# A change to a kernel

A Trainium2 kernel in raw Bass. Each change is traced through the code before it is run; then its result is given, and at the end why.

## The inputs

From the reference program:

~~~python
D_MODEL = 1024
BATCH = 1
SEQ = 1024
DEPTH = 2
CHUNK = 64
N_META = 16
HEAD_DIM = 64
N_GROUPS = 4
GROUP_W = D_MODEL // N_GROUPS
MIX_W = N_GROUPS * GROUP_W
CONV_K = 3
SWA_HEADS = GROUP_W // HEAD_DIM
SWA_KV_HEADS = SWA_HEADS // 2
SWA_GQA = SWA_HEADS // SWA_KV_HEADS
SWA_WINDOW = 128
SWA_WIN_CHUNKS = SWA_WINDOW // CHUNK
ROPE_THETA = 500000.0
ROPE_DIMS = HEAD_DIM // 4
RET_HEADS = GROUP_W // HEAD_DIM
RET_THETA = 10000.0
RET_EPS = 1e-6
RWKV_HEADS = GROUP_W // HEAD_DIM
DECAY_LORA = 32
A_LORA = 32
V_LORA = 32
G_LORA = 64
RWKV_GN_EPS = 64e-5
D_FF = 256 * round(8 * D_MODEL / 3 / 256)
LN_EPS = 1e-5
ALPHA = (2 * DEPTH) ** 0.25
BETA = (8 * DEPTH) ** -0.25
CONV_P = 3 * GROUP_W
SWA_P = SWA_HEADS * HEAD_DIM + 2 * SWA_KV_HEADS * HEAD_DIM
RET_P = 4 * GROUP_W
RWKV_SIZES = (GROUP_W, GROUP_W, GROUP_W, DECAY_LORA, A_LORA, G_LORA)
RWKV_P = sum(RWKV_SIZES)
IN_SIZES = (CONV_P, SWA_P, RET_P, RWKV_P)
IN_P = sum(IN_SIZES)
~~~

The reference program's inputs, by name, type and shape:

~~~text
x: float32 [1, 1024, 1024]
meta_tokens: float32 [16, 1024]
ln_in_g: float32 [1024]
ln_in_b: float32 [1024]
w_in: float32 [2, 1024, 3200]
conv_w: float32 [2, 3, 256]
swa_sinks: float32 [2, 4]
rwkv_mu: float32 [2, 896]
rwkv_w0: float32 [2, 256]
rwkv_w_up: float32 [2, 32, 256]
rwkv_a0: float32 [2, 256]
rwkv_a_up: float32 [2, 32, 256]
rwkv_g_up: float32 [2, 64, 256]
rwkv_k_k: float32 [2, 256]
rwkv_k_a: float32 [2, 256]
rwkv_r_k: float32 [2, 4, 64]
rwkv_gn_w: float32 [2, 256]
rwkv_gn_b: float32 [2, 256]
rwkv_v0: float32 [1, 256]
rwkv_v_down: float32 [1, 256, 32]
rwkv_v_up: float32 [1, 32, 256]
w_out: float32 [2, 1024, 1024]
ln1_g: float32 [2, 1024]
ln1_b: float32 [2, 1024]
ffn_w_up: float32 [2, 1024, 5632]
ffn_conv_w: float32 [2, 3, 5632]
ffn_w_down: float32 [2, 2816, 1024]
ln2_g: float32 [2, 1024]
ln2_b: float32 [2, 1024]
~~~

## The kernel

This version passes the check below. Parts that the changes do not touch are left out, as marked.

~~~python
from contextlib import ExitStack
import concourse.bass as bass
import numpy as np
from concourse import mybir
F32 = mybir.dt.float32
ALU = mybir.AluOpType
ACT = mybir.ActivationFunctionType
AX = mybir.AxisListType
DEPTH, D, META, SEQ = 2, 1024, 16, 1024
TOK = META + SEQ
P = 128
KD = D // P
D_FF = 2816
KF = D_FF // P
NUP = 2 * KF
HD = 64
ALPHA = (2 * DEPTH) ** 0.25
LN_EPS, RET_EPS, GN_EPS = 1e-5, 1e-6, 64e-5
DECAY_SCALE = float(np.exp(-0.5))
NEG = -1e30
SLOTS = 5
CHUNKS = [(0, META + 2 * P)] + [(META + 2 * P * c, 2 * P) for c in range(1, 4)]
NCH = len(CHUNKS)
CW = CHUNKS[0][1]
NU = DEPTH * NCH
NT = 1 + SEQ // P
TILES = [(0, META)] + [(META + P * j, P) for j in range(SEQ // P)]
def layer_of(u):
    return u // NCH
def chunk_of(u):
    return CHUNKS[u % NCH]
def span_of(u, ph):
    t0, n = chunk_of(u)
    skip = (META if ph else META - 2) if u == NCH else 0
    return t0 + skip, n - skip
def width(u, name):
    if name[:3] == "out" or name[:2] == "up":
        return span_of(u, 0)[1]
    return span_of(u, 1)[1] if name[:2] == "dn" else chunk_of(u)[1]
def tiles_of(u):
    c = u % NCH
    if c == 0:
        return [(0, 0, META), (1, META, P), (2, META + P, P)]
    return [(2 * c + 1, 0, P), (2 * c + 2, P, P)]
def nth_tile(u, j):
    return layer_of(u) * NT + j
def tiles_before(u):
    return nth_tile(u, tiles_of(u)[0][0])
IN_TILES = ["lo", "r0", "r1", "k0", "k1", "v0", "v1", "cc0", "cx0", "cb0", "cc1", "cx1", "cb1",
            "rq0", "rq1", "rk0", "rk1", "rv0", "rv1", "rg0", "rg1", "sq0", "sq1", "sk", "sv"]
N_IN = len(IN_TILES)
UNIQUE = N_IN + KD + NUP + KF
MIX_PART = ["lo", "r0", "r1", "k0", "k1", "v0", "v1"]
RET_PART = ["rq0", "rq1", "rk0", "rk1", "rv0", "rv1", "rg0", "rg1"]
CONV_PART = ["cc0", "cx0", "cb0", "cc1", "cx1", "cb1"]
SWA_PART = ["sq0", "sq1", "sk", "sv"]
def input_part(u):
    if u == 0:
        return MIX_PART + RET_PART + SWA_PART + CONV_PART
    return MIX_PART + ([] if u == 1 else RET_PART) + CONV_PART + SWA_PART
def in_order(u):
    out = []
    for name in input_part(u):
        out.append(name)
    return out
SMALL_BANK = dict(lw0=2, la0=3, lw1=5, la1=6, lg0=4, lg1=7, ss0=2, ss1=3, lt=4, lv0=5, lv1=6, bo0=2, bo1=3)
def small_order(u):
    return [name for name in SMALL_BANK if layer_of(u) or name not in ("lt", "lv0", "lv1")]
def last_small(u):
    return "lv1" if layer_of(u) else "ss1"
def small_by_vector(name):
    return name[0] == "b"
SMALL_AT, SMALL_FREED, SMALL_PREV = {}, {}, {}
# ... lines 74 to 82 left out
RWKV_START, INPUT_START, SIDE_START, ATTENTION_START = 12, 14, 20, 31
def all_blocks():
    out = [(0, name) for name in in_order(0)] + [(1, name) for name in RET_PART]
    for u in range(NU - 1):
        out += [(u, f"out{m}") for m in range(KD)]
        out += [(u + 1, name) for name in in_order(u + 1)]
        out += [(u, f"up{f}") for f in range(NUP)]
        if u == NU - 2:
            out += [(u + 1, f"out{m}") for m in range(KD)]
        out += [(u, f"dn{m}") for m in range(KD)]
    out += [(NU - 1, f"up{f}") for f in range(NUP)]
    return out + [(NU - 1, f"dn{m}") for m in range(KD)]
def nth_norm(i):
    return {2 * NU - 3: 2 * NU - 2, 2 * NU - 2: 2 * NU - 3}.get(i, i)
WARM = 22
LAST_VAR = 12
DOWN_ENDS = {(KF * m + KF - 1) // KD: m for m in range(KD)}
BLOCKS = all_blocks()
AT = {key: i for i, key in enumerate(BLOCKS)}
assert len(AT) == len(BLOCKS)
def by_vector(name):
    return name[:3] == "out" or name[:2] == "dn"
MEAN_BANK, VAR_BANK = 5, 4
FREED = []
# ... lines 107 to 123 left out
USES = all_uses()
LEVELS = 5
def levels_of(j):
    return 3 if j == 0 else LEVELS
def groups_of(u):
    tiles = tiles_of(u)
    return [tiles[:1], tiles[1:]] if u % NCH == 0 else [tiles]
def nth_group(u, i):
    return layer_of(u) * (NCH + 1) + (u % NCH + 1 if u % NCH else i)
def levels_before(group):
    return sum(levels_of(0 if g % (NCH + 1) == 0 else 1) for g in range(group))
C_SIZES = dict(ident=128, eps=3, zero=2, first_end=0, ones=128, maskML=2 * HD, lvl=LEVELS * HD,
               m2=HD, m2T=HD, i64=HD, reset=CW, mean=128, dmask=512, qdec=256, kdec=256, kdecM=256, glen=4, swmask=208, swmask1=208)
C_AT = {}
for _c, _s in C_SIZES.items():
    C_AT[_c] = sum(C_SIZES[m] for m in C_AT)
NC_COLS = sum(C_SIZES.values())
P_SIZES = dict(mu=7, w0=2, a0=2, v0=2, k_k=2, k_a=2, r_k=2, gn_w=2, gn_b=2, conv=6, ffn=3 * NUP, sink=4,
               up=256, vdown=64, vup=256, ln1=2 * KD, ln2=2 * KD)
P_AT = {}
for _c, _s in P_SIZES.items():
    P_AT[_c] = sum(P_SIZES[m] for m in P_AT)
NP_COLS = sum(P_SIZES.values())
ROW = {name: i for i, name in enumerate(
    ["lo", "r0", "r1", "k0", "k1", "v0", "v1", "q0", "q1", "b0", "b1", "lg0", "lg1", "bo0", "bo1", "pr0", "pr1",
     "rq0", "rq1", "rk0", "rk1", "rv0", "rv1", "rg0", "rg1", "qd0", "qd1", "sq0", "sq1"])}
NROW = len(ROW)
MIXED = ["lo", "r0", "r1", "k0", "k1", "v0", "v1"]
TEMP = dict(d0=0, d1=1, p0=2, p1=3, sk=4, cc1=5, cx1=6, cb1=7, cc0=8, cx0=9, cb0=10, lv0=11, lv1=12, lt=13,
            m70=14, m71=15, m60=16, m61=17, s0=18, s1=19, la0=20, la1=21, tq0=18, tq1=19, tk=20)
KPAD = META + HD
WIN = KPAD + P
def alongside(main, *sides):
    for _ in main:
        for side in sides:
            next(side, None)
def together(main, *sides):
    alongside(main, *sides)
    rest(*sides)
def rest(*sides):
    live = list(sides)
    while live:
        live = [side for side in live if next(side, "ended") != "ended"]
def advance(program, steps):
    for _ in range(steps):
        next(program, None)
def chain(*programs):
    for program in programs:
        yield from program
def until_attention(u):
    for _ in range(ATTENTION_START - SIDE_START - 11 if u == 0 else 0):
        yield
def late(steps, program):
    for _ in range(steps):
        yield
    yield from program
def build(nc, x, meta, weights, params, ln_in, ln_rows, consts, tables, out):
    with ExitStack() as ctx:
        def sb(name, cols):
            return ctx.enter_context(nc.sbuf_tensor(name, [P, cols], F32))
# ... lines 184 to 203 left out
        YW = sb("YW", 768)
        SC = sb("SC", 4 * WIN)[:, :].rearrange("p (h s) -> p h s", h=4)
# ... lines 206 to 209 left out
        par = sb("par", DEPTH * NP_COLS)
        small = sb("small", 300)
        ln_in_sb = sb("ln_in_cols", 2 * KD)
        BK = wset[:, 0:1024].rearrange("p (i t m k) -> p i t m k", i=2, t=2, m=2)
        X = wset[:, 1024:2048].rearrange("p (i h k) -> p i h k", i=2, h=4)
        S1 = wset[:, 2048:3072].rearrange("p (i h m s) -> p i h m s", i=2, h=4, m=2)
        TT = wset[:, 3072:4096].rearrange("p (m i h s) -> p i h m s", i=2, h=4, m=2)
        Y1 = wset[:, 4096:4608]
        GT = wset[:, 4096:4352].rearrange("p (c t k) -> p c t k", c=2, t=2)
# ... lines 219 to 221 left out
        ET = wset[:, 5376:5632].rearrange("p (t s) -> p t s", t=2)
        ysq = wset[:, 0:768]
        PR = prpt[:, 0:4 * WIN].rearrange("p (h s) -> p h s", h=4)
        PT = prpt[:, 1024:2048].rearrange("p (m h s) -> p m h s", m=2, h=4)
# ... lines 226 to 229 left out
        def c(name, n=None):
            a = C_AT[name]
            return con[:, a:a + (n or C_SIZES[name])]
        def pc(u, name, i=0):
            a = layer_of(u) * NP_COLS + P_AT[name] + i
            return par[:, a:a + 1]
        def pcs(u, name):
            a = layer_of(u) * NP_COLS + P_AT[name]
            return par[:, a:a + P_SIZES[name]]
        def row(name, n, a=0):
            return rows[:, ROW[name], 2 + a:2 + a + n]
        def row2(name, n, a=0):
            return rows[:, ROW[name + "0"]:ROW[name + "0"] + 2, 2 + a:2 + a + n]
        def temp(name, n):
            return gT[:, TEMP[name], 0:n]
        def temp2(name, n):
            return gT[:, TEMP[name + "0"]:TEMP[name + "0"] + 2, 0:n]
        ident = c("ident")
        eps_ln, eps_ret, eps_gn = (con[:, C_AT["eps"] + i:C_AT["eps"] + i + 1] for i in range(3))
        psum = ctx.enter_context(nc.psum_tensor("psum", [P, 8, 512], F32))
        def bank(b):
            return psum[:, b, :]
        R0, R1, R2, R3, BX, BY = 2, 3, 4, 5, 6, 7
        at = [0]
        def small_cols(n):
            at[0] += n
            return small[:, at[0] - n:at[0]]
        bn3, mv3, sd3, rstd3 = ([small_cols(n) for _ in range(3)] for n in (12, 2, 1, 1))
        PCp = small_cols(36).rearrange("p (t c) -> p t c", t=2)
        ws1, ws2, ws3 = (small_cols(12) for _ in range(3))
        bn_end, mv_end = small_cols(96).rearrange("p (i s) -> p i s", i=2), small_cols(4).rearrange("p (i s) -> p i s", i=2)
        sd_end, rstd_end, warm = small_cols(2), small_cols(2), small_cols(1)
        mx, nm, rsum, es, den, rden, sk4 = (small_cols(4) for _ in range(7))
        def sem(name):
            return ctx.enter_context(nc.semaphore(name))
        S = {name: sem(name) for name in (
            "blk", "evA", "evV", "small", "smallA", "smallV", "down_k", "mixed", "halo7", "lo_act", "kx", "ksq", "rkp", "cum", "dexp",
            "conv", "vec", "r_turn", "a_turn", "k_turn", "r_rope", "r_qd", "a_rope", "fconv", "g_silu", "glu",
            "dm_sum", "n_mean", "n_mean_out", "n_var", "n_var_out", "ln_cent", "ln_sq", "ln_sqs", "ln_rstd", "ln_norm", "ln_hT",
            "w_tr", "w_trc", "w_s1", "w_s2", "w_mask1", "w_mask2", "w_t0", "w_unit", "w_pool", "w_y1", "w_y1m", "w_tt",
            "w_ttc", "w_lkv", "w_lkvc", "w_au", "w_auc", "w_get", "w_gt1", "w_gts", "w_ets", "w_fc", "w_z", "w_znew",
            "w_y", "w_yc", "w_cent", "w_sq", "w_ssq", "w_sd", "w_norm", "w_yT", "w_yTc", "w_mix",
            "r_tr", "r_kc", "r_vc", "r_sc", "r_sm", "r_state", "r_o", "r_oc", "r_ssq", "r_sd", "r_mix",
            "a_kept", "a_window", "a_vt", "a_vtc", "a_sc", "a_scm", "a_max", "a_exp", "a_es", "a_pn", "a_pt", "a_ptc",
            "a_oT", "a_mix",
            "in_first", "in_ident", "in_con", "in_par", "in_bn", "in_mv", "in_sd", "in_rstd", "in_norm", "in_T", "in_hT", "in_hT_v", "init",
            "tab_loaded", "end_rows", "end_tok", "end_stats", "end_mv", "end_sd", "end_cent", "end_tile", "end_T", "end_a", "end_v")}
        s_slot = [sem(f"slot{i}_loaded") for i in range(SLOTS)]
        s_x = [sem(f"in_x{j}") for j in range(NT)]
        s_out = [sem(f"out_done{i}") for i in range(2)]
        block = ctx.enter_context(nc.Block())
        def input_rows(j):
            if j == 0:
                return wset[:META, 0:D].rearrange("p (k d) -> p k d", k=KD)
            return hT[:, :, TILES[j][0]:TILES[j][0] + P]
        def load_input(j, eng):
            src = x[0, P * (j - 1):P * j, :] if j else meta
            eng.dma_start(input_rows(j), src.rearrange("s (k d) -> s k d", k=KD)).then_inc(s_x[j], 16)
        def later_inputs(u, input_tile):
            return [input_tile(j) for j, _, _ in tiles_of(u + 2)] if u + 2 < NCH else []
        def turned(a, b):
            return [(a[32 * g:32 * g + 32], b[32 * (g ^ 1):32 * (g ^ 1) + 32]) for g in range(4)]
        def freed_sem(i):
            return S["evV" if by_vector(BLOCKS[i][1]) else "evA"]
        def chunks_in(n):
            return [(cc, min(n, HD), slice(HD * cc, HD * cc + min(n, HD))) for cc in range(max(n // HD, 1))]
        def part(l, h):
            return (h // 2, h % 2) if l % 2 else (h % 2, h // 2)
        def exchanged(l, h):
            return 0 < l < LEVELS and part(l, h)[0] == 1
        def part_at(l, i, h):
            return HD * (2 * i + part(l, h)[1])
        def y1_at(ng, l, i, h):
            if ng == 2 and l:
                return 256 * part(l, h)[0] + part_at(l, i, h)
            return 256 * i + HD * h
        def znew_before(nth):
            return sum(1 if i % NT == 0 else 2 for i in range(nth))
        def end_bank(i, m):
            return bank(R0 + 2 * i + m // 4)[:, (m % 4) * P:(m % 4 + 1) * P]
        def last_tiles():
            return [(u, j, off) for u in range(NU - NCH, NU) for j, off, n in tiles_of(u) if j]
        @block.sync
        def _(sp):
            def turn_retention(u):
                n, r = chunk_of(u)[1], ROW["rq0"]
                sp.wait_ge(S["r_rope"], 4 * u)
                sp.wait_ge(S["evA"], FREED[AT[u, "rk1"]])
                for dst, src in turned(raw[:, 0:4, 0:n], rows[:, r:r + 4, 2:2 + n]):
                    sp.dma_start(dst, src).then_inc(S["r_turn"], 16)
            def turn_attention(u):
                n, r, t = chunk_of(u)[1], ROW["sq0"], TEMP["tq0"]
                sp.wait_ge(S["smallV"], SMALL_FREED[u, "bo1"])
                sp.wait_ge(S["evA"], FREED[AT[u, "sq1"]])
                for dst, src in turned(gT[:, t:t + 2, 0:n], rows[:, r:r + 2, 2:2 + n]):
                    sp.dma_start(dst, src).then_inc(S["a_turn"], 16)
            def turn_key(u):
                n = chunk_of(u)[1]
                sp.wait_ge(S["evA"], FREED[AT[u, "sk"]])
                for dst, src in turned(temp("tk", n), temp("sk", n)):
                    sp.dma_start(dst, src).then_inc(S["k_turn"], 16)
# ... lines 331 to 336 left out
            for i, (l, which, u, name, q) in enumerate(USES):
# ... lines 338 to 352 left out
                if i == 2:
                    sp.dma_start(con[:, first:], consts[:, first:]).then_inc(S["in_con"], 16)
                if name == ("rg1" if u == 1 else "lo"):
                    t0, n = chunk_of(u)
                    if u:
# ... lines 358 to 389 left out
            def store(u):
                for i, (uu, j, off) in enumerate(last_tiles()):
                    if uu == u:
                        if u == NU - 1:
                            g.wait_ge(S["end_tile"], j - NT + 3)
                        else:
                            g.wait_ge(S["end_a"], i + 1)
                            g.wait_ge(S["end_v"], i + 1)
                        g.dma_start(out[0, P * (j - 1):P * j, :], obuf[:, i % 2, :]).then_inc(s_out[i % 2], 16)
# ... lines 399 to 408 left out
        def _(a):
            act = a.activation
            def evac(u, name, dst, func=ACT.Copy, bias=None, parts=P):
                i, n = AT[u, name], width(u, name)
                a.wait_ge(S["blk"], i + 1)
                kw = {} if bias is None else dict(bias=bias[:parts])
                act(dst[:parts], psum[:parts, i % 2, :n], func, **kw).then_inc(S["evA"], 1)
            def input_tile(j):
                t0, n = TILES[j]
# ... lines 418 to 430 left out
            def ln_squares(i):
                t0, n = span_of(i // 2, i % 2)
                for m in range(KD):
                    a.wait_ge(S["ln_cent"], KD * nth_norm(i) + m + 1)
                    if m >= 3:
                        a.wait_ge(S["ln_sqs"], 7 * nth_norm(i) + max(m - 3, 1))
                    act(sqb[:, m % 3, :n], hT[:, m, t0:t0 + n], ACT.Square).then_inc(S["ln_sq"], 1)
                    yield
            def ln_root(i):
                n = span_of(i // 2, i % 2)[1]
                a.wait_ge(S["n_var"], nth_norm(i) + 1)
                act(rstdT[:, :n], bank(VAR_BANK)[:, :n], ACT.Sqrt, bias=eps_ln).then_inc(S["n_var_out"], 1)
            def ln_affine(i):
                u, ph = divmod(i, 2)
                t0, n = span_of(u, ph)
                gb = pcs(u, "ln2" if ph else "ln1")
                for m in range(KD):
                    a.wait_ge(S["ln_norm"], KD * nth_norm(i) + m + 1)
                    act(hT[:, m, t0:t0 + n], hT[:, m, t0:t0 + n], ACT.Identity, bias=gb[:, KD + m:KD + m + 1],
                        scale=gb[:, m:m + 1]).then_inc(S["ln_hT"], 1)
            def small(u, name, dst, func=ACT.Copy, bias=None, parts=P):
                n = chunk_of(u)[1]
                a.wait_ge(S["small"], SMALL_AT[u, name] + 1)
                kw = {} if bias is None else dict(bias=bias[:parts])
                act(dst[:parts], psum[:parts, SMALL_BANK[name], :n], func, **kw).then_inc(S["smallA"], 1)
            def project(u):
                n, l = chunk_of(u)[1], layer_of(u)
                squares = ln_squares(2 * (u - 1)) if u else iter(())
                def feature(name):
                    i = AT[u, name]
                    a.wait_ge(S["blk"], i + 1)
                    act(last7[:, u % 2, MIXED.index(name):MIXED.index(name) + 1], psum[:, i % 2, n - 1:n], ACT.Copy)
                    act(row(name, n), psum[:, i % 2, :n], ACT.Copy).then_inc(S["evA"], 1)
                def fine():
                    return range(2 if u == 0 else 0)
# ... lines 466 to 469 left out
                for i, name in enumerate(input_part(u)):
                    if u == 0 and i >= RWKV_START:
                        yield
                    if i == 2:
                        a.wait_ge(S["mixed"], 7 * u + 1)
                        act(row("lo", n)[0:32], row("lo", n)[0:32], ACT.Tanh).then_inc(S["lo_act"], 1)
                        act(row("lo", n)[64:128], row("lo", n)[64:128], ACT.Sigmoid).then_inc(S["lo_act"], 1)
                    if u and i == 10:
                        ln_root(2 * (u - 1))
# ... lines 479 to 513 left out
            def values(u):
                n = chunk_of(u)[1]
                i, first = AT[u, "sv"], n - 2 * P
                a.wait_ge(S["a_kept"], u + 1)
                a.wait_ge(S["blk"], i + 1)
                if first:
                    act(vbuf[:, :, 0:META], psum[:, i % 2, None, 0:META].broadcast_to([P, 2, META]), ACT.Copy)
                act(vbuf[:, :, KPAD:], psum[:, i % 2, first:n].rearrange("p (b s) -> p b s", b=2), ACT.Copy).then_inc(S["evA"], 1)
            def project_retention(u):
                n = chunk_of(u)[1]
                a.wait_ge(S["r_mix"], u)
                for name in RET_PART:
                    yield
                    evac(u, name, row(name, n), ACT.Silu if name[1] == "g" else ACT.Copy)
                    yield
            def copy_parts(l, dst, col):
                src = psum[:, R0:R0 + 2, col:col + 256]
                if l % 2:
                    return act(dst.rearrange("p i (x a) s -> p x i (a s)", x=2),
                               src.rearrange("p x (i q) -> p x i q", i=2), ACT.Copy)
                return act(dst.rearrange("p i (a x) s -> p x (i a) s", x=2), src.rearrange("p x (g s) -> p x g s", s=HD), ACT.Copy)
            def heads_out(Y, i, n, even, odd):
                y = Y[:n, i * 256:(i + 1) * 256].rearrange("p (t h k) -> p t h k", t=2, h=2)
                act(y[:, :, 0], even[:n, 0:128].rearrange("p (t k) -> p t k", t=2), ACT.Copy)
                return act(y[:, :, 1], odd[:n, 0:128].rearrange("p (t k) -> p t k", t=2), ACT.Copy)
            def rwkv(u):
                for gi, group in enumerate(groups_of(u)):
# ... lines 541 to 593 left out
                    a.wait_ge(S["w_au"], g_ + 1)
                    act(Xg, psum[:n, R2:R2 + ng, :].rearrange("p i (h k) -> p (i h) k", h=4), ACT.Copy).then_inc(S["w_auc"], 1)
                    yield
                    for j, off, n in group:
# ... lines 598 to 632 left out
            def side(u):
# ... lines 634 to 646 left out
                a.wait_ge(S["r_ssq"], u + 1)
                act(rsd[:, :, :n], psum[:, BX:BX + 2, :n], ACT.Sqrt, bias=eps_ret, scale=1.0 / HD).then_inc(S["r_sd"], 1)
                yield
                yield
# ... lines 651 to 677 left out
            def finish_tiles(u):
                for i, (uu, j, off) in enumerate(last_tiles()):
                    if uu == u:
                        a.wait_ge(S["end_T"], 2 * i + 1)
                        if i >= 2:
                            a.wait_ge(s_out[i % 2], 16 * (i // 2))
                        act(obuf[:, i % 2, 0:512], bank(BX), ACT.Copy).then_inc(S["end_a"], 1)
                        yield
                        yield
            def ffn(u):
# ... lines 688 to 690 left out
                def silu(m):
                    a.wait_ge(S["fconv"], NUP * u + 2 * m + 2)
                    act(tmpG[:, m % 2, :n], tmpG[:, m % 2, :n], ACT.Silu).then_inc(S["g_silu"], 1)
                for f in range(NUP):
                    i, buf = AT[u, f"up{f}"], raw[:, f % 4, :]
                    if NUP * u + f >= 4:
                        a.wait_ge(S["fconv"], NUP * u + f - 3)
                    act(buf[:, 0:2], last2[:, (u - 1) % 2, f, :] if u % NCH else c("zero"), ACT.Copy)
                    a.wait_ge(S["blk"], i + 1)
                    act(last2[:, u % 2, f, :], psum[:, i % 2, n - 2:n], ACT.Copy)
                    act(buf[:, 2:2 + n], psum[:, i % 2, :n], ACT.Copy).then_inc(S["evA"], 1)
                    if f % 2 == 0 and f:
                        silu(f // 2 - 1)
# ... lines 704 to 741 left out
            a.wait_ge(S["end_mv"], 2)
            act(sd_end, mv_end[:, :, 1], ACT.Sqrt, bias=eps_ln).then_inc(S["end_sd"], 1)
        @block.tensor
        def _(pe):
            mm = pe.matmul
            used = [0]
            def next_slot():
                i = used[0]
                used[0] += 1
                pe.wait_ge(s_slot[i % SLOTS], 16 * (i // SLOTS + 1))
                return slots[:, i % SLOTS, :]
            def bank_free(i):
                if i >= 2:
                    pe.wait_ge(freed_sem(i - 2), FREED[i - 2])
            def transpose(dst, src, n):
                return pe.transpose(dst, src, ident[:n, :n])
            def feature(u, name, pairs, steps_after=()):
                i, n = AT[u, name], width(u, name)
                bank_free(i)
                for k, (lhsT, rhs) in enumerate(pairs):
                    ins = mm(psum[:, i % 2, :n], lhsT, rhs, start=k == 0, stop=k == len(pairs) - 1)
                    if k in steps_after:
                        yield
                ins.then_inc(S["blk"], 1)
            def dense(u, name, src, steps_after=()):
                w = next_slot()
                yield from feature(u, name, [(w[:, k * P:(k + 1) * P], src[k]) for k in range(KD)], steps_after)
            def small(u, name, pairs, parts=P):
                prev, b, n = SMALL_PREV[u, name], SMALL_BANK[name], chunk_of(u)[1]
                if u and b in (MEAN_BANK, VAR_BANK):
                    norm_banks_free()
                if prev:
                    pe.wait_ge(S["smallV" if small_by_vector(prev) else "smallA"], SMALL_FREED[u, prev])
                for k, (lhsT, rhs) in enumerate(pairs):
                    ins = mm(psum[:parts, b, :n], lhsT, rhs, start=k == 0, stop=k == len(pairs) - 1)
                ins.then_inc(S["small"], 1)
            def h_of(u):
                t0, n = chunk_of(u)
                return [hT[:, k, t0:t0 + n] for k in range(KD)]
            sums = dict(n_mean=0, n_var=0)
            def norm_banks_free():
                pe.wait_ge(S["n_mean_out"], sums["n_mean"])
                if sums["n_var"]:
                    pe.wait_ge(S["n_var_out"], sums["n_var"])
            def ln_mean(i):
                n, inst = span_of(i // 2, i % 2)[1], nth_norm(i)
                pe.wait_ge(S["dm_sum"], 7 * inst + 7)
                if inst:
                    pe.wait_ge(S["n_mean_out"], inst)
                mm(bank(MEAN_BANK)[:, :n], c("mean"), xsum[:, inst % 2, :n], start=True, stop=True).then_inc(S["n_mean"], 1)
                sums["n_mean"] += 1
            def ln_var(i):
                n, inst = span_of(i // 2, i % 2)[1], nth_norm(i)
                pe.wait_ge(S["ln_sqs"], 7 * inst + 7)
                if inst:
                    pe.wait_ge(S["n_var_out"], inst)
                mm(bank(VAR_BANK)[:, :n], c("mean"), sqsum[:, :n], start=True, stop=True).then_inc(S["n_var"], 1)
                sums["n_var"] += 1
            def input_tile(j):
                t0, n = TILES[j]
                yield
                if j >= 3:
                    yield
                pe.wait_ge(S["in_norm"], j + 1)
                if j >= 3:
                    pe.wait_ge(S["in_hT"], j)
                if j in (3, 4):
                    pe.wait_ge(S["smallA"], SMALL_FREED[0, last_small(0)])
                elif j >= 5:
                    pe.wait_ge(S["a_mix"], tiles_before((j - 1) // 2 - 1) + len(tiles_of((j - 1) // 2 - 1)))
                for k in range(KD):
                    ins = transpose(bank((R0 + 2 * j if j < 3 else BX) + k // 4)[:, (k % 4) * P:(k % 4) * P + n],
                                    input_rows(j)[:n, k, :], n)
                ins.then_inc(S["in_T"], 1)
                yield
            def project(u):
                n, h, l = chunk_of(u)[1], h_of(u), layer_of(u)
                a = l * NP_COLS
                up = par[:, a + P_AT["up"]:a + P_AT["up"] + 256]
                vdown = [par[:, a + P_AT["vdown"] + 32 * ct:a + P_AT["vdown"] + 32 * ct + P] for ct in range(2)]
                vup = par[:, a + P_AT["vup"]:a + P_AT["vup"] + 256]
                if l == 0:
                    pe.wait_ge(S["in_hT"], tiles_of(u)[-1][0] + 1)
                    if u == 0:
                        pe.wait_ge(S["in_hT_v"], 3)
                else:
                    pe.wait_ge(S["ln_hT"], KD * (2 * (u - NCH) + 2))
                for i, name in enumerate(input_part(u)):
                    if u and i == 2:
                        ln_mean(2 * (u - 1))
                    if u and i == 10:
                        pe.wait_ge(S["smallA"], SMALL_FREED[u, "lg0"])
                        ln_var(2 * (u - 1))
                    yield from dense(u, name, h, (3,) if u == 0 and i >= RWKV_START else ())
                    if i == 3:
                        pe.wait_ge(S["in_par"], 16)
                        pe.wait_ge(S["lo_act"], 2 * u + 2)
                        for ranks in ((("lw", 0, 32), ("la", 32, 32)), (("lg", 64, 64),)):
                            for ct in range(2):
                                for tag, base, rank in ranks:
                                    small(u, f"{tag}{ct}",
                                          [(up[base:base + rank, ct * P:(ct + 1) * P], row("lo", n)[base:base + rank])])
                    if i == 6:
                        pe.wait_ge(S["in_con"], 16)
                        pe.wait_ge(S["ksq"], 2 * u + 2)
                        for ct in range(2):
                            small(u, f"ss{ct}", [(c("ones"), temp(f"m6{ct}", n))])
                    if l and i == 7:
                        pe.wait_ge(S["mixed"], 7 * u + 7)
                        small(u, "lt", [(vdown[ct], row(f"v{ct}", n)) for ct in range(2)])
                    if l and i == 8:
                        pe.wait_ge(S["smallA"], SMALL_FREED[u, "lt"])
                        for ct in range(2):
                            small(u, f"lv{ct}", [(vup[:, ct * P:(ct + 1) * P], temp("lt", n))])
                    if i == 10:
                        pe.wait_ge(S["rkp"], 2 * u + 2)
                        for ct in range(2):
                            small(u, f"bo{ct}", [(c("ones"), temp(f"la{ct}", n))])
                    yield
                yield
            def project_retention(u):
                pe.wait_ge(S["in_hT"], tiles_of(u)[-1][0] + 1)
                for name in RET_PART:
                    yield from dense(u, name, h_of(u), (3,))
                    yield
            def tile_out(u, i, j, n):
                nth = nth_tile(u, j)
                if nth:
                    pe.wait_ge(S["w_znew"], znew_before(nth))
                    pe.wait_ge(S["w_yc"], nth)
                for h in range(4) if j else ():
                    ct, pb = h // 2, HD * (h % 2)
                    for cc, w, cs in chunks_in(n):
                        mm(bank(R0 + cc)[pb:pb + HD, ct * HD:(ct + 1) * HD], X[cs, i, h, 0:HD], BK[cs, i, ct, 0, pb:pb + HD],
                           start=True, stop=True)
                for ct in range(2):
                    o = P + ct * HD
                    for h in (2 * ct, 2 * ct + 1):
                        pb = HD * (h % 2)
                        for cc, w, cs in chunks_in(n):
                            mm(bank(R0 + cc)[pb:pb + HD, o:o + HD], BK[cs, i, ct, 1, pb:pb + HD], Vt[i][cs, h * HD:(h + 1) * HD],
                               start=True, stop=False)
                    for h in (2 * ct, 2 * ct + 1):
                        pb = HD * (h % 2)
                        for cc, w, cs in chunks_in(n):
                            mm(bank(R0 + cc)[pb:pb + HD, o:o + HD], BK[cs, i, ct, 0, pb:pb + HD], X[cs, i, h, HD:],
                               start=False, stop=True)
                if j:
                    for h in range(4):
                        ct, pb = h // 2, HD * (h % 2)
                        for cc, w, cs in chunks_in(n):
                            mm(bank(R0 + cc)[pb:pb + HD, 256 + ct * HD:256 + (ct + 1) * HD], X[cs, i, h, 0:HD],
                               S1[cs, i, h, 0, :], start=True, stop=True)
                def y_out(h):
                    return bank(R2 + h % 2)[:, h // 2 * HD:(h // 2 + 1) * HD]
                def to(h, cs):
                    return slice(HD - cs.start, 2 * HD - cs.start) if h % 2 and j else cs
                for ct in range(2):
                    for h in (2 * ct, 2 * ct + 1):
                        for cc, w, cs in chunks_in(n):
                            mm(y_out(h)[to(h, cs)], S2[i][cs, h, 0, :w], Vt[i][cs, h * HD:(h + 1) * HD],
                               start=h < 2, stop=False, skip_group_check=True)
                    for h in (2 * ct, 2 * ct + 1):
                        for cc, w, cs in chunks_in(n):
                            ins = mm(y_out(h)[to(h, cs)], S1[cs, i, h, 0, :w], X[cs, i, h, HD:],
                                     start=False, stop=j == 0, skip_group_check=True)
                ins.then_inc(S["w_get"], 1)
                yield
                if j:
# ... lines 911 to 914 left out
                    for cc in range(2):
                        ci = 1 + 2 * (j - 1) + cc
                        pe.wait_ge(S["w_znew"], znew_before(nth) + cc)
                        for h in range(4):
                            ct, pb = h // 2, HD * (h % 2)
                            ins = mm(bank(R0)[pb:pb + HD, ct * HD:(ct + 1) * HD], GT[pb:pb + HD, cc, ct, :],
                                     Zb[pb:pb + HD, ci % 2, ct, :], start=True, stop=True)
                        ins.then_inc(S["w_z"], 1)
                        for h in range(4):
                            ct, pb = h // 2, HD * (h % 2)
                            ins = mm(y_out(h)[to(h, slice(HD * cc, HD * cc + HD))], ET[pb:pb + HD, ct, HD * cc:HD * cc + HD],
                                     Zb[pb:pb + HD, ci % 2, ct, :], start=False, stop=True, skip_group_check=True)
                        if cc:
# ... lines 928 to 930 left out
            def rwkv(u):
                first = 1 + ROW["lo"]
                pe.wait_ge(S["smallV"], SMALL_FREED[u, "bo1"])
                if u:
                    norm_banks_free()
                for gi, group in enumerate(groups_of(u)):
                    g_, ng, n, j0 = nth_group(u, gi), len(group), group[0][2], group[0][0]
# ... lines 938 to 961 left out
                    def scores(tag, b, col, off):
                        for ct in range(2):
                            for hh in range(2):
                                for cc, w, cs in chunks_in(n):
                                    a0, pb = 2 + off + HD * cc, HD * hh
                                    dst = bank(b + hh)[:, col:col + 256].rearrange("p (t m s) -> p t m s", t=2, m=2)
                                    ins = mm(dst[cs, ct, :, :w], rows[pb:pb + HD, ROW[f"{tag}{ct}"], a0:a0 + w],
                                             rows[pb:pb + HD, first + ct:first + ct + 7:6, a0:a0 + w], start=True, stop=True)
                        return ins
                    def pairs(b, off):
                        for ct in range(2):
                            for hh in range(2):
                                for cc, w, cs in chunks_in(n):
                                    a0, pb = 2 + off + HD * cc, HD * hh
                                    ins = mm(bank(b + hh)[cs, 256 + ct * HD:256 + ct * HD + w],
                                             rows[pb:pb + HD, ROW[f"q{ct}"], a0:a0 + w],
                                             rows[pb:pb + HD, ROW[f"b{ct}"], a0:a0 + w], start=True, stop=True)
                        return ins
# ... lines 980 to 995 left out
                    def at(l, h, cs):
                        return slice(HD - cs.start, 2 * HD - cs.start) if ng == 2 and exchanged(l, h) else cs
                    def y1(l, i, h, cs):
                        a0 = y1_at(ng, l, i, h)
                        return Y1[at(l, h, cs), a0:a0 + w]
                    def to_y1(l, i, h, cs):
                        if ng == 2 and l:
                            b, a0 = R0 + part(l, h)[0], part_at(l, i, h)
                        else:
                            b, a0 = R2, 256 * i + HD * h
                        return bank(b)[at(l, h, cs), a0:a0 + w]
                    def first_product(l, i, h):
                        for _, _, cs in chunks_in(n):
                            ins = mm(to_y1(l, i, h, cs), S1[cs, i, h, 1, :w], TT[cs, i, h, 0, :w], start=True, stop=True)
                        return ins
                    def inverse(l, i, h):
                        if ng == 1:
                            b, a0 = R0, HD * h
                        elif l == 0:
                            b, a0 = R3, 256 * i + HD * h
                        else:
                            b, a0 = R0 + part(l, h)[0], P + part_at(l, i, h)
                        for _, _, cs in chunks_in(n):
                            ins = mm(bank(b)[cs, a0:a0 + w], TT[at(l, h, cs), i, h, 1, :w], y1(l, i, h, cs),
                                     start=True, stop=True)
                        return ins
                    def transposed(l, i, h):
                        if ng == 1:
                            b, a0 = R1, HD * h
                        elif l == 0 or l == levels - 1:
                            b, a0 = R0 + part(max(l, 1), h)[0], part_at(max(l, 1), i, h)
                        else:
                            b, a0 = R0 + h, HD * i
                        for _, _, cs in chunks_in(n):
                            ins = mm(bank(b)[at(l + 1, h, cs), a0:a0 + w], y1(l, i, h, cs), TT[at(l, h, cs), i, h, 1, :w],
                                     start=True, stop=True)
                        return ins
# ... lines 1033 to 1131 left out
                    def out_T(h):
                        return bank(BX)[HD * (h % 2):HD * (h % 2) + HD, h // 2 * P:h // 2 * P + n_]
# ... lines 1134 to 1186 left out
            def finish_tiles(u):
                for i, (uu, j, off) in enumerate(last_tiles()):
                    if uu == u:
                        pe.wait_ge(S["ln_hT"], KD * (nth_norm(2 * u + 1) + 1))
                        pe.wait_ge(S["a_mix"], tiles_before(min(u + 2, NU - 1)) + len(tiles_of(min(u + 2, NU - 1))))
                        if i:
# ... lines 1193 to 1201 left out
            def mixer_out(u):
# ... lines 1203 to 1209 left out
                for m in range(KD):
# ... lines 1211 to 1213 left out
                    if 0 < u < NU - 1 and m == 4:
                        ln_var(2 * u - 1)
            def up(u):
                t0, n = span_of(u, 0)
                h = [hT[:, k, t0:t0 + n] for k in range(KD)]
                pe.wait_ge(S["ln_hT"], KD * (nth_norm(2 * u) + 1))
                for f in range(NUP):
                    rest(dense(u, f"up{f}", h))
                    yield
# ... lines 1223 to 1248 left out
            def to_tokens(u, m):
                pe.wait_ge(S["evV"], FREED[AT[u, f"dn{m}"]])
                if m % 4:
                    pe.wait_ge(S["end_stats"], m)
                for i, (j, off, n) in enumerate(tiles_of(u)):
                    t0 = TILES[j][0]
                    ins = transpose(end_bank(i, m), hT[:, m, t0:t0 + P], P)
                ins.then_inc(S["end_tok"], 1)
            def last_norms(u):
                ln_mean(2 * u + 1)
                for _ in range(LAST_VAR):
                    yield
                ln_var(2 * u + 1)
                for _ in range(5):
                    yield
                yield from finish_tiles(u)
# ... lines 1265 to 1287 left out
        def _(v):
            tt, ts, stt = v.tensor_tensor, v.tensor_scalar, v.scalar_tensor_tensor
            done = [0]
            def step(ins):
                ins.then_inc(S["vec"], 1)
                done[0] += 1
                return done[0]
            def after(k):
                v.wait_ge(S["vec"], k)
            def read_out(u, name):
                v.wait_ge(S["evA"], FREED[AT[u, name]])
# ... lines 1299 to 1323 left out
            def residual(u, m, ph):
                t0, n = span_of(u, ph)
                i, inst = AT[u, f"dn{m}" if ph else f"out{m}"], nth_norm(2 * u + ph)
                x, xs = hT[:, m, t0:t0 + n], xsum[:, inst % 2, :n]
                v.wait_ge(S["blk"], i + 1)
                stt(x, x, ALPHA, psum[:, i % 2, :n], ALU.mult, ALU.add).then_inc(S["evV"], 1)
                if m == 0 or (u, ph) == (NU - 1, 1):
                    return
                v.wait_ge(S["evV"], FREED[i])
                if m > 1:
                    v.wait_ge(S["dm_sum"], 7 * inst + m - 1)
                tt(xs, hT[:, 0, t0:t0 + n] if m == 1 else xs, x, ALU.add).then_inc(S["dm_sum"], 1)
            def ln_center(i):
                u, ph = divmod(i, 2)
                inst = nth_norm(i)
                t0, n = span_of(u, ph)
                v.wait_ge(S["n_mean"], inst + 1)
                v.tensor_copy(meanT[:, :n], bank(MEAN_BANK)[:, :n]).then_inc(S["n_mean_out"], 1)
                v.wait_ge(S["n_mean_out"], inst + 1)
                for m in range(KD + 2):
                    if m < KD:
                        x = hT[:, m, t0:t0 + n]
                        tt(x, x, meanT[:, :n], ALU.subtract).then_inc(S["ln_cent"], 1)
                    if m >= 3:
                        q = m - 2
                        v.wait_ge(S["ln_sq"], KD * inst + q + 1)
                        if q > 1:
                            v.wait_ge(S["ln_sqs"], 7 * inst + q - 1)
                        tt(sqsum[:, :n], sqb[:, 0, :n] if q == 1 else sqsum[:, :n], sqb[:, q % 3, :n],
                           ALU.add).then_inc(S["ln_sqs"], 1)
                    yield
            def ln_normalize(i):
                u, ph = divmod(i, 2)
                inst = nth_norm(i)
                t0, n = span_of(u, ph)
                v.wait_ge(S["n_var_out"], inst + 1)
                v.reciprocal(rstdT[:, :n], rstdT[:, :n]).then_inc(S["ln_rstd"], 1)
                v.wait_ge(S["ln_cent"], KD * (inst + 1))
                v.wait_ge(S["ln_rstd"], inst + 1)
                for m in range(KD):
                    x = hT[:, m, t0:t0 + n]
                    tt(x, x, rstdT[:, :n], ALU.mult).then_inc(S["ln_norm"], 1)
            def project(u):
                t0, n = chunk_of(u)
# ... lines 1368 to 1376 left out
                def mix(name):
                    i = MIXED.index(name)
                    v.wait_ge(S["in_par"], 16)
                    read_out(u, name)
                    if 7 * u + i >= 2:
                        v.wait_ge(S["mixed"], 7 * u + i - 1)
                    d = temp(f"d{i % 2}", n)
                    k = step(tt(d, rows[:, ROW[name], 1:1 + n], row(name, n), ALU.subtract))
                    after(k)
                    stt(row(name, n), d, pc(u, "mu", mu_at[name]), row(name, n), ALU.mult, ALU.add).then_inc(S["mixed"], 1)
                    return 7 * u + i + 1
                def key_scale(ct, k):
                    v.wait_ge(S["mixed"], k)
                    ts(row(f"q{ct}", n), row(f"k{ct}", n), pc(u, "k_k", ct), None, ALU.mult).then_inc(S["kx"], 1)
# ... lines 1391 to 1451 left out
                def rotate_swa(i, x, t):
                    v.wait_ge(S["k_turn" if i == 2 else "a_turn"], 64 * (u + 1))
                    step(tt(x, x, tab[:, 2, :n], ALU.mult))
                    k = step(tt(t, t, tab[:, 3, :n], ALU.mult))
                    after(k)
                    tt(x, x, t, ALU.add).then_inc(S["a_rope"], 1)
# ... lines 1458 to 1499 left out
            def product_out(u, name):
                v.wait_ge(S["small"], SMALL_AT[u, name] + 1)
                return psum[:, SMALL_BANK[name], :chunk_of(u)[1]]
            def rotations(u):
# ... lines 1504 to 1544 left out
            def project_retention(u):
                conv = chain(short_conv(u - 1, 0), short_conv(u - 1, 1))
                for _ in RET_PART:
                    yield
                    next(conv, None)
                    yield
                    next(conv, None)
                rest(conv)
# ... lines 1553 to 1586 left out
            def rwkv(u):
# ... lines 1588 to 1593 left out
                    def masked(dst, b, col):
                        if w == HD:
                            return tt(dst.rearrange("p (t b) m s -> p b t (m s)", b=2),
                                      psum[:, b:b + 2, col:col + 256].rearrange("p b (t s) -> p b t s", t=2),
                                      c("maskML")[:, None, None, :].broadcast_to([P, 2, 2, 2 * HD]), ALU.mult)
                        for hh in range(2):
                            ins = tt(dst[:n, hh::2, :, :w], bank(b + hh)[:, col:col + 256].rearrange(
                                "p (t m s) -> p t m s", t=2, m=2)[:n, :, :, :w], msk, ALU.mult)
                        return ins
# ... lines 1603 to 1635 left out
                def wide(t):
                    return t[:, :4 * nt, None].broadcast_to([P, 4 * nt, HD])
# ... lines 1638 to 1656 left out
                for ct in range(2):
                    m = mixT[:, 6 + ct, :n]
                    k = step(stt(m, m, pc(u, "gn_w", ct), row(f"bo{ct}", n), ALU.mult, ALU.add))
                    after(k)
                    stt(m, m, pc(u, "gn_b", ct), row(f"lg{ct}", n), ALU.add, ALU.mult).then_inc(S["w_mix"], 1)
                yield
            def side(u):
# ... lines 1664 to 1734 left out
            def finish_tiles(u):
                for i, (uu, j, off) in enumerate(last_tiles()):
                    if uu == u:
                        v.wait_ge(S["end_T"], 2 * i + 2)
                        if i >= 2:
                            v.wait_ge(s_out[i % 2], 16 * (i // 2))
                        v.tensor_copy(obuf[:, i % 2, 512:1024], bank(BY)).then_inc(S["end_v"], 1)
                        yield
                        yield
            def mixer_out(u):
                if u == 0:
                    rest(rotations(1))
                program = later_norm(2 * u - 1) if 0 < u < NU - 1 else iter(())
                for m in range(KD):
                    residual(u, m, 0)
                    advance(program, 3)
                rest(program)
            def later_norm(inst):
                yield from ln_center(inst)
                yield
                yield
                yield
                yield
                yield
                ln_normalize(inst)
            def up(u):
                n = span_of(u, 0)[1]
                def glu(m):
                    v.wait_ge(S["g_silu"], KF * u + m + 1)
                    tt(gT[:, m, :n], gT[:, m, :n], tmpG[:, m % 2, :n], ALU.mult).then_inc(S["glu"], 1)
                for f in range(NUP):
                    m, s = divmod(f, 2)
                    src, w = raw[:, f % 4, :], layer_of(u) * NP_COLS + P_AT["ffn"] + 3 * f
                    y = tmpG[:, m % 2, :n] if s else gT[:, m, :n]
                    v.wait_ge(S["evA"], FREED[AT[u, f"up{f}"]])
                    k = step(ts(y, src[:, 2:2 + n], par[:, w + 2:w + 3], None, ALU.mult))
                    after(k)
# ... lines 1772 to 1778 left out
            def down(u):
                for q in range(KF):
                    if u == NU - 1 and q - 1 in DOWN_ENDS:
                        token_stats(DOWN_ENDS[q - 1])
                    if q in DOWN_ENDS:
                        residual(u, DOWN_ENDS[q], 1)
                    if u == NU - 2 and q in DOWN_ENDS and DOWN_ENDS[q] == 0:
                        rest(ln_center(2 * u + 2))
                    if u == NU - 2 and q in DOWN_ENDS and DOWN_ENDS[q] == 3:
                        ln_normalize(2 * u + 2)
                    yield
            def token_stats(m):
                v.wait_ge(S["end_tok"], m + 1)
                for i in range(2):
                    ins = v.bn_stats(bn_end[:, i, 6 * m:6 * m + 6], end_bank(i, m))
                ins.then_inc(S["end_stats"], 1)
            def last_norms(u):
                yield
                yield from ln_center(2 * u + 1)
                for _ in range(LAST_VAR - 10):
                    yield
                ln_normalize(2 * u + 1)
                yield
                yield
                yield
                yield
                yield from finish_tiles(u)
# ... lines 1806 to 1843 left out
def constants():
    con = np.zeros((P, NC_COLS), np.float64)
    def put(name, a):
        a = np.asarray(a, np.float64).reshape(a.shape[0], -1)
        con[:a.shape[0], C_AT[name]:C_AT[name] + a.shape[1]] = a
# ... lines 1849 to 1881 left out
    put("eps", np.tile([LN_EPS, RET_EPS, GN_EPS], (P, 1)))
    pos = np.arange(TOK, dtype=np.float32)
    def rope(dim, theta):
        inv = (1.0 / (np.float32(theta) ** (np.arange(0, dim, 2, dtype=np.float32) / np.float32(dim)))).astype(np.float32)
        ang = (pos[None, :] * inv[:, None]).astype(np.float32).astype(np.float64)
        return np.cos(ang), np.sin(ang)
# ... lines 1888 to 1896 left out
HEAD_ORDER = np.concatenate([np.arange(8), np.arange(16, 40), np.arange(8, 16), np.arange(40, HD)])
def lay_out(i):
    a = {k: np.asarray(v) for k, v in i.items()}
    G = 256
# ... lines 1901 to 1905 left out
        tag, ct = (name, 0) if name in ("lo", "sk", "sv") else (name[:-1], int(name[-1]))
# ... lines 1907 to 1917 left out
    up = a["ffn_w_up"].reshape(DEPTH, KD, P, 2, KF, P).transpose(0, 4, 3, 2, 1, 5)
# ... lines 1919 to 1922 left out
    def put(name, v):
        p[:, :v.shape[1], P_AT[name]:P_AT[name] + v.shape[2]] = v
    def cols(v):
        return v.reshape(DEPTH, -1, P).transpose(0, 2, 1)
# ... lines 1927 to 1945 left out
def kernel(**inputs):
    import concourse.bacc as bacc
    from concourse.bass_utils import run_bass_kernel_spmd
    nc = bacc.Bacc("TRN2", target_bir_lowering=False, num_devices=1)
    arrays = {f"in_{k}": np.ascontiguousarray(v) for k, v in lay_out(inputs).items()}
    args = [nc.dram_tensor(k, v.shape, F32, kind="ExternalInput").ap() for k, v in arrays.items()]
    out = nc.dram_tensor("out_0", (1, SEQ, D), F32, kind="ExternalOutput").ap()
    build(nc, *args, out)
    r = run_bass_kernel_spmd(nc, [arrays], core_ids=[0])
    return r.results[0]["out_0"]
~~~

## The check

Each version is built for the chip and then run in the instruction-level simulator with its race detector on. The run must end, and the outputs must be finite and agree with the reference within bounds. A version can fail by a data race, a semaphore race, a deadlock, NaN or inf, wrong values, a read of memory that it has not written, or a refusal by the build. The simulator fills memory that was never written with NaN and refuses most reads of bytes that still belong to an earlier tile.

## Change 1, to the kernel above

~~~diff
--- before.py
+++ after.py
@@ -775,6 +775,20 @@
                 for k, (lhsT, rhs) in enumerate(pairs):
                     ins = mm(psum[:parts, b, :n], lhsT, rhs, start=k == 0, stop=k == len(pairs) - 1)
                 ins.then_inc(S["small"], 1)
+            def low_rank(u, up, lo, n):
+                def gate(half, ct):
+                    a0 = HD + 32 * half
+                    return mm(psum[:, SMALL_BANK[f"lg{ct}"], :n], up[a0:a0 + 32, ct * P:(ct + 1) * P], lo[a0:a0 + 32],
+                              start=half == ct, stop=half != ct)
+                for ct in range(2):
+                    for tag, a0 in (("lw", 0), ("la", 32)):
+                        small(u, f"{tag}{ct}", [(up[a0:a0 + 32, ct * P:(ct + 1) * P], lo[a0:a0 + 32])])
+                    if ct == 0:
+                        for gct in range(2):
+                            gate(gct, gct)
+                    else:
+                        for gct in range(2):
+                            gate(1 - gct, gct).then_inc(S["small"], 1)
             def h_of(u):
                 t0, n = chunk_of(u)
                 return [hT[:, k, t0:t0 + n] for k in range(KD)]
@@ -836,11 +850,7 @@
                     if i == 3:
                         pe.wait_ge(S["in_par"], 16)
                         pe.wait_ge(S["lo_act"], 2 * u + 2)
-                        for ranks in ((("lw", 0, 32), ("la", 32, 32)), (("lg", 64, 64),)):
-                            for ct in range(2):
-                                for tag, base, rank in ranks:
-                                    small(u, f"{tag}{ct}",
-                                          [(up[base:base + rank, ct * P:(ct + 1) * P], row("lo", n)[base:base + rank])])
+                        low_rank(u, up, row("lo", n), n)
                     if i == 6:
                         pe.wait_ge(S["in_con"], 16)
                         pe.wait_ge(S["ksq"], 2 * u + 2)
~~~

### Trace

1. Hunk 1 adds `low_rank` and the inner `gate`. `gate(half, ct)` writes bank `SMALL_BANK["lg{ct}"]` (4 for lg0, 7 for lg1), all 128 partitions, n columns, from 32 contraction rows starting at 64 or 96 of `up` and `lo`. `lw`/`la` still go through `small`. Two gates increment `S["small"]`. Hunk 2 replaces the triple loop at i == 3 by one call; `row("lo", n)` is passed as `lo`.

2. Operands. The old lg call used rows 64:128 of `up` and `row("lo", n)`. The new halves are 64:96 and 96:128, the same bytes under the same names, and their sum is the same product. Start partitions 64 and 96 are legal row positions: the Trainium skill's tensor engine page lists 0/32/64/96. n is at most 272 fp32, so 1088 bytes fit one bank. `lo` is ready through `pe.wait_ge(S["lo_act"], 2 * u + 2)`, which stays before the call.

3. Issue order by hand.
 - ct = 0: lw0 (rows 0:32, bank 2), la0 (rows 32:64, bank 3), gate(0,0) (rows 64:96, bank 4, start True, stop False), gate(1,1) (rows 96:128, bank 7, start True, stop False).
 - ct = 1: lw1 (rows 0:32, bank 5), la1 (rows 32:64, bank 6), gate(1,0) (rows 96:128, bank 4, start False, stop True), gate(0,1) (rows 64:96, bank 7, start False, stop True).

 Each bank gets one start and one stop, in that order. No other start falls in bank 4 or 7 between, so the accumulation bits survive.

4. Does the semaphore count still match the readers? Increments come as lw0, la0, lw1, la1, lg0, lg1, the order of `SMALL_BANK` filtered by `small_order`. The gates without an increment are the first halves only. Each lg increment rides on the closing matmul, and matmuls complete in program order, so a reader of lg0 finds both halves issued and done. The count closes at six per unit, as before. The lines assigning `SMALL_AT` are left out, but the order that feeds them is unchanged.

5. Removed waits. The old `small(u, "lg0")` ran `norm_banks_free()` for bank 4 (`VAR_BANK`) when u > 0. Now gate(0,0) writes bank 4 before lw1's `norm_banks_free()`. Can it overwrite the variance before ScalarE's `ln_root` reads it? Take u = 2. The last `ln_var` before it is ln_var(1), issued in mixer_out(1) at m == 4. VectorE's `mixer_out` advances `later_norm(1)` by 3 after every residual. `ln_center` yields 10 times, five bare yields follow, and the 16th step runs `ln_normalize`, whose first line is `v.wait_ge(S["n_var_out"], inst + 1)`. Step 16 comes in the advance after m = 5, before residual(1, 6, 0). PE's dense "lo" of project(2) calls `bank_free(i)`, which waits for `FREED` of out6 on `evV`. That increment follows the wait on n_var_out, so the read is ordered. For u = 1 no variance was issued; for u = 7, mixer_out(6) gives the same chain.

6. Previous small users of banks 4 and 7. From u = 1 on, `ln_var` at i == 10 follows `pe.wait_ge(S["smallA"], SMALL_FREED[u, "lg0"])`, so that unit's lg0 is evacuated before the next unit's gates. For layer 1, lt is waited for before lv0. Bank 7 holds lg1 alone among the smalls, and its values feed `row("lg{ct}")`, consumed before w_mix. The waits in PE's mixer_out and finish_tiles that tie down the rest are left out. The first product of u = 0 follows `in_hT` and `in_hT_v` at 3, which covers the start-up transposes. No fault is shown here.

7. Neighbours on TensorE. Are the two writes into bank 4 ordered with each other? gate(0,0) occupies row tile 64 and gate(1,0) row tile 96. Both write bank 4, partitions 0 to 127, the same columns. In bank 7 it is gate(1,1) on row tile 96 and then gate(0,1) on row tile 64. The Trainium skill's PSUM page says different row tiles may not access one bank at the same time, that software must synchronize them, and that two such writes into one bank × quadrant raise PSUM_COLLISION, or silently give wrong sums when narrow. Its tensor engine page has matmuls on different row tiles starting about 4 ns apart.

8. What lies between the paired gates? In bank 4: gate(1,1), lw1's `norm_banks_free()`, lw1, la1. `n_mean_out` comes from VectorE's copy of the mean and says nothing about gate(0,0). At u = 0 even `norm_banks_free` is skipped by `if u and b in ...`. The first gates have no increment, so no wait anywhere can name their completion. Between gate(1,1) and gate(0,1) there is equally no wait on `small` by PE.

9. Does the interleaving keep them apart by timing? gate(1,0) shares row tile 96 with gate(1,1), and gate(0,0) completes no later than gate(1,1), because completion follows program order. So gate(1,0) can hardly stream while gate(0,0) is writing, and gate(0,1) is issued after gate(1,0). That argues for safety on silicon, but it rests on row-tile occupancy, not on a semaphore. The skill asks for synchronization here and gives no exception for an occupied tile.

10. How does the passing code treat this case? `scores` and `pairs` put row half `pb` into `bank(b + hh)`. The state products of `tile_out` send chunk cc into `bank(R0 + cc)`. `to(h, cs)` and `exchanged` swap halves so that, in a given bank, one row half always feeds the same output quadrants: in bank 3, for h = 1 of `transposed` at odd l, row 0 goes to partition 64, as `inverse` does for exchanged heads. Where `y_out` receives a quadrant from the other row half (`ET[pb]` with cc = 1, h = 0), `pe.wait_ge(S["w_znew"], ...)` stands before it. The old lw, la and lg smalls also had one row tile per bank among themselves. The new gates are the first printed place where two row tiles accumulate into the same bank × quadrant with no semaphore.

11. Deadlock: the remaining waits are a subset of the old ones in the old order, so no new cycle arises. Values in program order are right up to fp32 summation order. No unwritten bytes are read.

12. Ranking. Arithmetic, counts, operand bytes and the moved bank-4 write all close. What stays open is the unsynchronized pair of row-tile writes in banks 4 and 7, reached already at u = 0, i == 3. A detector ordering PE writes across row tiles only through semaphores would report a PSUM conflict there; one that honours tile occupancy or plain queue order would let it pass. The forecast is a race on bank 4 between gate(0,0) and gate(1,0), with moderate confidence.

Verdict before the run: it fails with a data race (chance of passing: 32 in 100).

### Result

The version failed with a data race.

~~~text
PsumBankConflict: PSUM bank conflict (core 0): PE WRITE(psum) and the earlier PE WRITE(psum) both use PSUM bank 4, partitions 0-31, and nothing orders them: the earlier instruction is PE instruction #81 and engine PE is only synchronized with PE instructions through #62. PSUM collision: two Tensor Engine matmuls from different row tiles (stationary operands at SBUF partitions 64 and 96, tiling mode 32x128) write the same PSUM bank quadrant (partitions 0-127 and 0-127) without ordering. The PE array runs different row tiles of one tiling mode concurrently; on trn2 this is NRT error 1004 (PSUM_COLLISION) at 4 or more fp32 columns per matmul and silently wrong sums at 1-2 columns.
Prior Instruction I-6301 :  PE Matmult out=[dt.float32@psum_set+2048:[[4096, 128], [1, 272]]] in=[dt.float32@rows_set+508546:[[7946, 32], [1, 272]], dt.float32@par_set+99109:[[1546, 32], [1, 128]]] start_tensor_calc=True stop_tensor_calc=False tile_size=(32, 128) tile_position=(64, 0) 
Current Instruction I-6305 :  PE Matmult out=[dt.float32@psum_set+2048:[[4096, 128], [1, 272]]] in=[dt.float32@rows_set+762818:[[7946, 32], [1, 272]], dt.float32@par_set+148581:[[1546, 32], [1, 128]]] start_tensor_calc=False stop_tensor_calc=True tile_size=(32, 128) tile_position=(96, 0)  update:S[small]++1
~~~

## Trying a fix

Steps 7 and 8 found this fault. PE instruction #81, I-6301, is gate(0,0) on row tile 64; I-6305 is gate(1,0) on row tile 96, both in bank 4. PE is synchronized only through #62. Bank 7 has the same slip between gate(1,1) and gate(0,1).

~~~diff
--- before.py
+++ after.py
@@ -272,5 +272,5 @@
             "r_tr", "r_kc", "r_vc", "r_sc", "r_sm", "r_state", "r_o", "r_oc", "r_ssq", "r_sd", "r_mix",
             "a_kept", "a_window", "a_vt", "a_vtc", "a_sc", "a_scm", "a_max", "a_exp", "a_es", "a_pn", "a_pt", "a_ptc",
-            "a_oT", "a_mix",
+            "a_oT", "a_mix", "gate_half",
             "in_first", "in_ident", "in_con", "in_par", "in_bn", "in_mv", "in_sd", "in_rstd", "in_norm", "in_T", "in_hT", "in_hT_v", "init",
             "tab_loaded", "end_rows", "end_tok", "end_stats", "end_mv", "end_sd", "end_cent", "end_tile", "end_T", "end_a", "end_v")}
@@ -786,6 +786,7 @@
                     if ct == 0:
                         for gct in range(2):
-                            gate(gct, gct)
+                            gate(gct, gct).then_inc(S["gate_half"], 1)
                     else:
+                        pe.wait_ge(S["gate_half"], 2 * u + 2)
                         for gct in range(2):
                             gate(1 - gct, gct).then_inc(S["small"], 1)
~~~

Both opening halves now increment gate_half, and TensorE waits for 2u + 2 before either closing half, so banks 4 and 7 are both ordered. The count gains two per unit, and both increments precede the wait, so no deadlock arises. One semaphore is added, and the small count stays. The remaining risk is the opening gate in bank 4, which now precedes lw1's norm_banks_free; the wait for out6 should cover that, though it partly rests on unprinted lines. Chance of passing: 88 in 100.

The patched version passed the check.

The run confirms that the semaphore order satisfies the check and that the earlier bank-4 write, now without `norm_banks_free()` before it, brought no fault; it was not run on a chip. The patch cures the fault: the closing halves start only after both opening halves complete. It gives up any overlap between them and keeps the interleaving. The bank 7 half of the wait was not tested alone.

## Why change 1 failed

The rule comes from the message and from the Trainium skill's PSUM page: different row tiles of one tiling mode must not write one bank quadrant at the same time, and software must order them. Before the change each lg product was one matmul over rows 64:128, so a single matmul filled the bank.

The skill gives a collision error as the chip's penalty for overlapping writes. Whether this sequence overlaps was not run: `gate(1, 1)` occupies row tile 96 in between.

The trace in hindsight. Step 7 decided it, with step 8 showing that none of the waits between the pair covers the completion of the first gate.

Step 8 is false where it says "no wait anywhere can name their completion". Matmuls complete in program order, so a PE wait on the `small` increment of lw1 or la1 would cover both first gates. The failing version simply has no such wait.

The result settles the doubt of step 12 about the detector: neither tile occupancy nor queue order counted as ordering. Step 9's argument about the chip stays open. The wait that step 5 lists as removed, `norm_banks_free()` before the first write to bank 4, remains absent in the patched version, and no fault was reported there; step 6 rested partly on left-out lines.

To carry over. When matmuls from different row tiles of one tiling mode write one PSUM bank quadrant, whether or not they accumulate into the same columns, check for a semaphore wait or an explicit drain between them that covers the completion of the earlier one. A contraction split into partial matmuls at different start partitions is one such case. Interleaved matmuls on the same queue did not count as that ordering here.
